# Interleaving two float32 tensors element by element along the last axis

A Trainium2 kernel in Tile, and a series of changes to it. Each change is traced through the code, then its result is given.

The kernel cuts each input into `n` = 8 tiles of [128, 8192] float32 and keeps two buffers each for `x`, `y` and the woven output. The sync queue loads the tiles, apart from the first `y` tile on the scalar queue; the vector engine copies each half tile of `x` to the even columns and of `y` to the odd columns of `ot[h]`, and the scalar queue stores each `ot[h]`. Load completions raise `xsem[b]` and `ysem[b]`, each of the four copies per tile raises `woven` by 1, and each store raises `osem[h]` by 16, so every buffer is reused only after a wait on its earlier reader. At the end the scalar engine clears the semaphores, and `kernel_body` moves the first load of each of the two queues into the opening block.

## The reference

~~~python
import numpy as np
def setup_inputs():
    batch, seq, dim = 32, 256, 1024
    return {
        "x": np.random.randn(batch, seq, dim).astype(np.float32),
        "y": np.random.randn(batch, seq, dim).astype(np.float32),
    }
def reference(x: np.ndarray, y: np.ndarray) -> np.ndarray:
    batch, seq, dim = x.shape
    result = np.zeros((batch, seq, dim * 2), dtype=np.float32)
    result[..., 0::2] = x
    result[..., 1::2] = y
    return result.astype(np.float32)
import numpy as _np_drawn
_drawn = setup_inputs
def setup_inputs():
    _np_drawn.random.seed(255864058)
    return _drawn()
~~~

## The kernel

This version passes the check below.

~~~python
import concourse.bass as bass
import concourse.tile as tile
from concourse import mybir
def _interleave(nc, x, y, out):
    P = 128
    W = 8192
    H = W // 2
    total = 1
    for s in x.shape:
        total *= s
    n = total // (P * W)
    assert n * P * W == total
    def rows(ap, names, k):
        flat = ap.rearrange("b s d -> (b s d)")
        return flat[k * names : (k + 1) * names].rearrange("(p w) -> p w", p=P)
    fp32 = mybir.dt.float32
    xt = [nc.alloc_sbuf_tensor(f"xt{b}", [P, W], fp32).ap() for b in (0, 1)]
    yt = [nc.alloc_sbuf_tensor(f"yt{b}", [P, W], fp32).ap() for b in (0, 1)]
    ot = [nc.alloc_sbuf_tensor(f"ot{b}", [P, W], fp32).ap() for b in (0, 1)]
    xsem = [nc.alloc_semaphore(f"xsem{b}") for b in (0, 1)]
    ysem = [nc.alloc_semaphore(f"ysem{b}") for b in (0, 1)]
    woven = nc.alloc_semaphore("woven")
    osem = [nc.alloc_semaphore(f"osem{b}") for b in (0, 1)]
    xs = [rows(x, P * W, k) for k in range(n)]
    ys = [rows(y, P * W, k) for k in range(n)]
    os_ = [rows(out, 2 * P * W, k) for k in range(n)]
    nc.sync.dma_start(out=xt[0], in_=xs[0]).then_inc(xsem[0], 16)
    nc.scalar.dma_start(out=yt[0], in_=ys[0]).then_inc(ysem[0], 16)
    for k in range(n):
        b = k % 2
        if k >= 2:
            nc.sync.wait_ge(woven, 4 * (k - 2) + 3)
        if k:
            nc.sync.dma_start(out=xt[b], in_=xs[k]).then_inc(xsem[b], 16)
        if k >= 2:
            nc.sync.wait_ge(woven, 4 * (k - 2) + 4)
        if k:
            nc.sync.dma_start(out=yt[b], in_=ys[k]).then_inc(ysem[b], 16)
    for k in range(n):
        b = k % 2
        for h in (0, 1):
            c = slice(h * H, (h + 1) * H)
            if h == 0:
                nc.vector.wait_ge(xsem[b], 16 * (k // 2 + 1))
            if k:
                nc.vector.wait_ge(osem[h], 16 * k)
            nc.vector.tensor_copy(out=ot[h][:, 0::2], in_=xt[b][:, c]).then_inc(woven, 1)
            if h == 0:
                nc.vector.wait_ge(ysem[b], 16 * (k // 2 + 1))
            nc.vector.tensor_copy(out=ot[h][:, 1::2], in_=yt[b][:, c]).then_inc(woven, 1)
    for k in range(n):
        for h in (0, 1):
            nc.scalar.wait_ge(woven, 4 * k + 2 * h + 2)
            nc.scalar.dma_start(
                out=os_[k][:, h * W : (h + 1) * W], in_=ot[h]
            ).then_inc(osem[h], 16)
    nc.scalar.wait_ge(osem[0], 16 * n)
    used = sorted(s.num for s in [*xsem, *ysem, woven, osem[0]])
    assert used == list(range(used[0], used[-1] + 1)), used
    nc.scalar.sem_clear(range(used[0], used[-1] + 1))
    nc.scalar.nop(nofuse=True).wait_op(osem[1], 16 * n, "sem-ge").then_inc(
        osem[1], -16 * n
    )
def kernel_body(tc, x, y, out):
    nc = tc.nc
    tc.close()
    tc.compile()
    _interleave(nc, x, y, out)
    blocks = nc.main_func.blocks
    for engine in (mybir.EngineType.SP, mybir.EngineType.Activation):
        opening = blocks[0].instructions
        at, moved = next(
            (b, i)
            for b in blocks[1:]
            for i in b.instructions
            if i.engine == engine and i.opcode == "DMACopy"
        )
        assert not (moved.sync_info and moved.sync_info.on_wait)
        body = at.instructions
        body.remove(moved)
        gate = next(
            n
            for n, i in enumerate(opening)
            if i.engine == engine and i.opcode == "Drain"
        )
        opening.insert(gate, moved)
        at.instructions = body
        blocks[0].instructions = opening
_INS = ['x', 'y']
_OUTS = [((32, 256, 2048), 'float32')]
def kernel(**inputs):
    import numpy as _np
    import concourse.bacc as _bacc
    import concourse.tile as _tile
    from concourse import mybir as _mybir
    from concourse.bass_utils import run_bass_kernel_spmd as _run
    nc = _bacc.Bacc("TRN2", target_bir_lowering=False, num_devices=1)
    arrays, args = {}, []
    for name in _INS:
        a = _np.ascontiguousarray(inputs[name])
        if a.dtype.kind in "iu":
            a = a.astype(_np.int64)
        arrays[f"in_{name}_dram"] = a
        args.append(nc.dram_tensor(f"in_{name}_dram", a.shape, _mybir.dt.from_np(a.dtype), kind="ExternalInput").ap())
    for i, (shape, dtype) in enumerate(_OUTS):
        dt = _mybir.dt.from_np(_np.dtype(dtype))
        args.append(nc.dram_tensor(f"out_{i}_dram", shape, dt, kind="ExternalOutput").ap())
    with _tile.TileContext(nc) as tc:
        kernel_body(tc, *args)
    r = _run(nc, [arrays], core_ids=[0])
    got = tuple(r.results[0][f"out_{i}_dram"] for i in range(len(_OUTS)))
    return got[0]
~~~

## The check

Each version is built for the chip and then run in the instruction-level simulator with its race detector on. The run must end, and the outputs must be finite and agree with the reference within bounds. A version can fail by a data race (a PSUM bank conflict among them), a semaphore race, a deadlock, NaN or inf, wrong values, a read of memory that it has not written, or a refusal by the build. The simulator fills memory that was never written with NaN and refuses most reads of bytes that still belong to an earlier tile. Tile gives a tile its slot at its first write; tiles of one tag take their slots in the order in which the code first writes them, while other ready work may be reordered; a deadlock over slots is found when the kernel is built.

## Change 1, to the kernel above

~~~diff
--- before.py
+++ after.py
@@ -34,8 +34,7 @@
             nc.sync.dma_start(out=xt[b], in_=xs[k]).then_inc(xsem[b], 16)
         if k >= 2:
             nc.sync.wait_ge(woven, 4 * (k - 2) + 4)
-        if k:
-            nc.sync.dma_start(out=yt[b], in_=ys[k]).then_inc(ysem[b], 16)
+        nc.sync.dma_start(out=yt[b], in_=ys[k]).then_inc(ysem[b], 16)
     for k in range(n):
         b = k % 2
         for h in (0, 1):
~~~

This change drops the `if k:` guard, so the sync queue also loads `ys[0]` into `yt[0]` at `k == 0`, beside the opening load on the scalar queue. Two things are to be checked: whether each `ysem[b]` threshold implies that the load its copies read has landed, and whether every write to `yt[0]` is ordered against the other accesses to it.

With 8 tiles, `ysem[0]` serves tiles 0, 2, 4 and 6, and the vector engine waits for 16, 32, 48 and 64. The opening scalar load and the new sync load each add 16 for the same `ys[0]`. The count therefore reaches 32 with `ys[2]` not yet loaded, and the wait at `k == 2` no longer covers its copies. That fault bites at the third tile.

The opening `nc.scalar.dma_start(out=yt[0], in_=ys[0])` writes all of `yt[0]`, and the sync load at `k == 0` writes the same bytes. No wait precedes the sync load, because both `woven` waits sit under `if k >= 2`. The Trainium skill's DMA page states that transfers are ordered only by waiting for the full completion count, and sync waits on `ysem[0]` nowhere.

Two writes of `yt[0]` are thus in flight unordered before any copy reads it, ahead of the third tile. Their values are equal, so harm on a chip comes from the count, but the race detector already meets the unordered writes.

Verdict: it fails with a data race.

Result: the version failed with a data race.

~~~text
RaceCondition: Single-core race (core 0)
WRITE(yt0) without proper synchronization with prior op WRITE(yt0) that updates ysem0 to 16, but this WRITE only waited on ysem0 >= 0. Both are SDMA packets (numbered per (queue, engine) ring, over the whole run, in the order their producers registered them): prior is packets on HWDGE queue of Activation (qActDynamicHW) engines 0,1,2,3,4,5,6,7,8,9,10,11,12,13,14,15 (#0 on engine 0); current is packets on HWDGE queue of SP (qSPDynamicHW) engines 0,1,2,3,4,5,6,7,8,9,10,11,12,13,14,15 (#1 on engine 0): different DMA queues, and nothing but a waited semaphore orders packets across queues. Remedy:  [cut]
[cut]
~~~

## Change 2, to the kernel above

~~~diff
--- before.py
+++ after.py
@@ -18,14 +18,15 @@
     yt = [nc.alloc_sbuf_tensor(f"yt{b}", [P, W], fp32).ap() for b in (0, 1)]
     ot = [nc.alloc_sbuf_tensor(f"ot{b}", [P, W], fp32).ap() for b in (0, 1)]
     xsem = [nc.alloc_semaphore(f"xsem{b}") for b in (0, 1)]
+    hsem = nc.alloc_semaphore("hsem")
     ysem = [nc.alloc_semaphore(f"ysem{b}") for b in (0, 1)]
     woven = nc.alloc_semaphore("woven")
     osem = [nc.alloc_semaphore(f"osem{b}") for b in (0, 1)]
     xs = [rows(x, P * W, k) for k in range(n)]
     ys = [rows(y, P * W, k) for k in range(n)]
     os_ = [rows(out, 2 * P * W, k) for k in range(n)]
-    nc.sync.dma_start(out=xt[0], in_=xs[0]).then_inc(xsem[0], 16)
-    nc.scalar.dma_start(out=yt[0], in_=ys[0]).then_inc(ysem[0], 16)
+    nc.sync.dma_start(out=xt[0][:, :H], in_=xs[0][:, :H]).then_inc(xsem[0], 16)
+    nc.scalar.dma_start(out=xt[0][:, H:], in_=xs[0][:, H:]).then_inc(hsem, 16)
     for k in range(n):
         b = k % 2
         if k >= 2:
@@ -34,14 +35,15 @@
             nc.sync.dma_start(out=xt[b], in_=xs[k]).then_inc(xsem[b], 16)
         if k >= 2:
             nc.sync.wait_ge(woven, 4 * (k - 2) + 4)
-        if k:
-            nc.sync.dma_start(out=yt[b], in_=ys[k]).then_inc(ysem[b], 16)
+        nc.sync.dma_start(out=yt[b], in_=ys[k]).then_inc(ysem[b], 16)
     for k in range(n):
         b = k % 2
         for h in (0, 1):
             c = slice(h * H, (h + 1) * H)
             if h == 0:
                 nc.vector.wait_ge(xsem[b], 16 * (k // 2 + 1))
+            elif k == 0:
+                nc.vector.wait_ge(hsem, 16)
             if k:
                 nc.vector.wait_ge(osem[h], 16 * k)
             nc.vector.tensor_copy(out=ot[h][:, 0::2], in_=xt[b][:, c]).then_inc(woven, 1)
@@ -55,10 +57,10 @@
                 out=os_[k][:, h * W : (h + 1) * W], in_=ot[h]
             ).then_inc(osem[h], 16)
     nc.scalar.wait_ge(osem[0], 16 * n)
-    used = sorted(s.num for s in [*xsem, *ysem, woven, osem[0]])
+    used = sorted(s.num for s in [*xsem, hsem, *ysem, woven, osem[0]])
     assert used == list(range(used[0], used[-1] + 1)), used
     nc.scalar.sem_clear(range(used[0], used[-1] + 1))
-    nc.scalar.nop(nofuse=True).wait_op(osem[1], 16 * n, "sem-ge").then_inc(
+    nc.tensor.nop(nofuse=True).wait_op(osem[1], 16 * n, "sem-ge").then_inc(
         osem[1], -16 * n
     )
 def kernel_body(tc, x, y, out):
~~~

This change splits the first `x` load over the sync and scalar queues, moves the first `y` load to sync, and moves the closing `nop` to the tensor engine. Two things are to be checked: whether the `xsem[0]` and `hsem` waits cover both halves of `xt[0]` before their copies, and whether the scalar clear and tensor reset follow every use of their semaphores.

The sync load fills `xt[0][:, :H]` and adds 16 to `xsem[0]`; the scalar load fills `xt[0][:, H:]` and adds 16 to `hsem`. The next adder to `xsem[0]` is the load of `k == 2`, held behind `woven` at 3, after both `x` copies of tile 0. So 16 on `xsem[0]` means the first half has landed, and `hsem`, with one adder, covers the second half before its copy. The moved `y` load is the first of four on `ysem[0]`, which still counts 16 to 64.

Scalar passes its wait for `woven` at 32 before its last store, then waits for `osem[0]` at 128. All 32 copies are then complete, and every wait of the vector engine on `xsem`, `hsem`, `ysem` and `osem[0]` stands ahead of one of them. Sync passed its last wait, 24, before the `ys[7]` load that the vector engine awaited. The clear follows every use.

The tensor `nop` touches only `osem[1]`, which is not in `used`. It waits for 128, which needs the eighth store and so `woven` at 32; the vector engine's last `osem[1]` wait, 112, lies earlier.

Verdict: it passes the check.

Result: the version passed the check.

## Change 3, on top of change 2

~~~diff
--- before.py
+++ after.py
@@ -14,55 +14,59 @@
         flat = ap.rearrange("b s d -> (b s d)")
         return flat[k * names : (k + 1) * names].rearrange("(p w) -> p w", p=P)
     fp32 = mybir.dt.float32
-    xt = [nc.alloc_sbuf_tensor(f"xt{b}", [P, W], fp32).ap() for b in (0, 1)]
-    yt = [nc.alloc_sbuf_tensor(f"yt{b}", [P, W], fp32).ap() for b in (0, 1)]
-    ot = [nc.alloc_sbuf_tensor(f"ot{b}", [P, W], fp32).ap() for b in (0, 1)]
+    pair = [nc.alloc_sbuf_tensor(f"pair{b}", [P, 2 * W], fp32).ap() for b in (0, 1)]
+    xt = [p[:, :W] for p in pair]
+    yt = [p[:, W:] for p in pair]
+    ot = nc.alloc_sbuf_tensor("ot", [P, 2 * W], fp32).ap()
     xsem = [nc.alloc_semaphore(f"xsem{b}") for b in (0, 1)]
     hsem = nc.alloc_semaphore("hsem")
     ysem = [nc.alloc_semaphore(f"ysem{b}") for b in (0, 1)]
     woven = nc.alloc_semaphore("woven")
-    osem = [nc.alloc_semaphore(f"osem{b}") for b in (0, 1)]
+    osem = nc.alloc_semaphore("osem")
+    last = nc.alloc_semaphore("last")
     xs = [rows(x, P * W, k) for k in range(n)]
     ys = [rows(y, P * W, k) for k in range(n)]
     os_ = [rows(out, 2 * P * W, k) for k in range(n)]
     nc.sync.dma_start(out=xt[0][:, :H], in_=xs[0][:, :H]).then_inc(xsem[0], 16)
     nc.scalar.dma_start(out=xt[0][:, H:], in_=xs[0][:, H:]).then_inc(hsem, 16)
+    def load(k):
+        b = k % 2
+        if k:
+            nc.sync.dma_start(out=xt[b], in_=xs[k]).then_inc(xsem[b], 16)
+        nc.sync.dma_start(out=yt[b], in_=ys[k]).then_inc(ysem[b], 16)
+    load(0)
+    load(1)
+    for k in range(n):
+        nc.sync.wait_ge(woven, 4 * k + 4)
+        src = ot if k < n - 1 else pair[n % 2]
+        nc.sync.dma_start(out=os_[k], in_=src).then_inc(
+            osem if k < n - 1 else last, 16
+        )
+        if k + 2 < n:
+            load(k + 2)
     for k in range(n):
         b = k % 2
-        if k >= 2:
-            nc.sync.wait_ge(woven, 4 * (k - 2) + 3)
-        if k:
-            nc.sync.dma_start(out=xt[b], in_=xs[k]).then_inc(xsem[b], 16)
-        if k >= 2:
-            nc.sync.wait_ge(woven, 4 * (k - 2) + 4)
-        nc.sync.dma_start(out=yt[b], in_=ys[k]).then_inc(ysem[b], 16)
-    for k in range(n):
-        b = k % 2
-        for h in (0, 1):
-            c = slice(h * H, (h + 1) * H)
-            if h == 0:
-                nc.vector.wait_ge(xsem[b], 16 * (k // 2 + 1))
-            elif k == 0:
-                nc.vector.wait_ge(hsem, 16)
-            if k:
-                nc.vector.wait_ge(osem[h], 16 * k)
-            nc.vector.tensor_copy(out=ot[h][:, 0::2], in_=xt[b][:, c]).then_inc(woven, 1)
-            if h == 0:
+        dst = ot if k < n - 1 else pair[n % 2]
+        nc.vector.wait_ge(xsem[b], 16 * (k // 2 + 1))
+        if k == 0:
+            nc.vector.wait_ge(hsem, 16)
+        elif k < n - 1:
+            nc.vector.wait_ge(osem, 16 * k)
+        else:
+            nc.vector.wait_ge(woven, 4 * k)
+        for first, half in ((0, xt[b]), (1, yt[b])):
+            if first:
                 nc.vector.wait_ge(ysem[b], 16 * (k // 2 + 1))
-            nc.vector.tensor_copy(out=ot[h][:, 1::2], in_=yt[b][:, c]).then_inc(woven, 1)
-    for k in range(n):
-        for h in (0, 1):
-            nc.scalar.wait_ge(woven, 4 * k + 2 * h + 2)
-            nc.scalar.dma_start(
-                out=os_[k][:, h * W : (h + 1) * W], in_=ot[h]
-            ).then_inc(osem[h], 16)
-    nc.scalar.wait_ge(osem[0], 16 * n)
-    used = sorted(s.num for s in [*xsem, hsem, *ysem, woven, osem[0]])
+            for h in (0, 1):
+                nc.vector.tensor_copy(
+                    out=dst[:, 2 * h * H + first : 2 * (h + 1) * H : 2],
+                    in_=half[:, h * H : (h + 1) * H],
+                ).then_inc(woven, 1)
+    nc.sync.wait_ge(osem, 16 * (n - 1))
+    used = sorted(s.num for s in [*xsem, hsem, *ysem, osem, woven])
     assert used == list(range(used[0], used[-1] + 1)), used
-    nc.scalar.sem_clear(range(used[0], used[-1] + 1))
-    nc.tensor.nop(nofuse=True).wait_op(osem[1], 16 * n, "sem-ge").then_inc(
-        osem[1], -16 * n
-    )
+    nc.sync.sem_clear(range(used[0], used[-1] + 1))
+    nc.sync.nop(nofuse=True).wait_op(last, 16, "sem-ge").then_inc(last, -16)
 def kernel_body(tc, x, y, out):
     nc = tc.nc
     tc.close()
~~~

This change packs `x` and `y` tiles into `pair`, weaves into one `ot`, stores whole tiles from sync, and weaves the last tile into `pair[n % 2]`. Two things are to be checked: whether all reads and loads of `pair[n % 2]` are finished before the last weave overwrites it, and whether each reuse of `ot` and `pair` waits for its previous readers.

`n` is 8, so the last tile, `k == 7`, reads `pair[1]` and weaves into `pair[0]`. The last load into `pair[0]` is `load(6)`, and the vector engine waits for `xsem[0]` and `ysem[0]` at 64 before the copies of `k == 6` that read those loads; `if k + 2 < n` admits no `load(8)`. Those copies raise `woven` to 28, and `nc.vector.wait_ge(woven, 4 * k)` waits for 28 at `k == 7`. All loads and all reads of `pair[0]` are finished before the weave writes it.

For `k` from 1 to 6, `nc.vector.wait_ge(osem, 16 * k)` requires that all `k` earlier stores have finished reading `ot`. Sync issues `load(k + 2)` only after `woven` reaches `4 * k + 4`, when the four copies of tile `k` have read `pair[k % 2]`. The last store waits for 32 and reads a fully written `pair[0]`.

At the close sync has itself passed `woven` at 32 and waits for `osem` at 112, the sum of seven stores, before the clear. `last`, raised only by the eighth store, is outside `used` and is reset after its own wait.

Verdict: it passes the check.

Result: the version passed the check.

## Change 4, on top of change 2

~~~diff
--- before.py
+++ after.py
@@ -56,10 +56,10 @@
             nc.scalar.dma_start(
                 out=os_[k][:, h * W : (h + 1) * W], in_=ot[h]
             ).then_inc(osem[h], 16)
-    nc.scalar.wait_ge(osem[0], 16 * n)
+    nc.tensor.wait_ge(osem[0], 16 * n)
     used = sorted(s.num for s in [*xsem, hsem, *ysem, woven, osem[0]])
     assert used == list(range(used[0], used[-1] + 1)), used
-    nc.scalar.sem_clear(range(used[0], used[-1] + 1))
+    nc.tensor.sem_clear(range(used[0], used[-1] + 1))
     nc.tensor.nop(nofuse=True).wait_op(osem[1], 16 * n, "sem-ge").then_inc(
         osem[1], -16 * n
     )
~~~

This change moves the final wait on `osem[0]` and the `sem_clear` from the scalar engine to the tensor engine. Two things are to be checked: whether the scalar engine has passed its last wait on `woven` before the tensor engine clears it, and whether every increment of the cleared semaphores is ordered before that clear.

Scalar's last wait is `4 * k + 2 * h + 2` at `k == 7`, `h == 1`, which is 32, and it guards the last store of `ot[1]`. Before the clear the tensor engine waits only for `osem[0]` at 128. The eighth store of `ot[0]` completes that count, and scalar issued it after `woven` reached 30. Nothing it waits for there shows that scalar has passed its wait for 32. In the version it starts from, the clear followed that wait in scalar's own program.

`woven` gets 32 increments, the last two from the copies of `k == 7`, `h == 1`. The wait on `osem[0]` covers the first 30 and no more. The store of `ot[0]` can finish while the vector engine is still weaving `ot[1]`, so the clear is unordered against increments 31 and 32.

These two increments precede the scalar wait that depends on them, so they are the first to conflict. If the clear lands at 30, `woven` climbs from 0 to 2, scalar never sees 32, and the last store is never issued.

Verdict: it fails with a semaphore race.

Result: the version failed with a semaphore race.

~~~text
SemaphoreRace: PE (I-208) clears semaphore 105:woven from 32 to 0 but is not ordered after these increments of it, which may then land after it:
  DVE (I-173) (incremented it to 31)
  DVE (I-174) (incremented it to 32)
~~~

## Change 5, on top of change 2

~~~diff
--- before.py
+++ after.py
@@ -35,7 +35,8 @@
             nc.sync.dma_start(out=xt[b], in_=xs[k]).then_inc(xsem[b], 16)
         if k >= 2:
             nc.sync.wait_ge(woven, 4 * (k - 2) + 4)
-        nc.sync.dma_start(out=yt[b], in_=ys[k]).then_inc(ysem[b], 16)
+        if k:
+            nc.sync.dma_start(out=yt[b], in_=ys[k]).then_inc(ysem[b], 16)
     for k in range(n):
         b = k % 2
         for h in (0, 1):
~~~

This change restores the `if k:` guard on the sync load of `yt[b]`, so that load is issued only from `k == 1` onward. Two things are to be checked: whether some DMA fills `yt[0]` with `ys[0]` before the first weave reads it, and whether `ysem[0]` can reach each threshold without depending on copies that wait for it.

In the version it starts from, the two opening loads both fill halves of `xt[0]`, and the sync load at `k == 0` was the one that put `ys[0]` into `yt[0]`. With `if k:` in front of it, no line loads `ys[0]`. The first DMA into `yt[0]` is now the one for `ys[2]`.

The vector engine still waits for `ysem[0]` at 16 before the first `y` copy of tile 0. The first adder to `ysem[0]` is the load at `k == 2` on sync. Ahead of it on the same queue stands `nc.sync.wait_ge(woven, 4 * (k - 2) + 3)`, a wait for 3.

The circle closes as follows. The vector engine copies the first half of `xt[0]`, which brings `woven` to 1, and stops for `ysem[0]`. Sync issues the loads of `k == 1` and stops for `woven` at 3. Scalar stops for `woven` at 2, so no store is issued, and the tensor `nop` never sees `osem[1]` rise. Vector needs sync's load and sync needs two more copies from vector, so neither advances.

Verdict: it deadlocks.

Result: the version deadlocked.

~~~text
DeadlockException: Deadlock detected!
simulate(): machine quiescent with 7 timeline(s) still parked — deadlock:
  Core 0: DVE waits for SP, SP waits for DVE.
  Core 0: DVE is stuck at I-114 (TensorCopy, kernel.py:53): ysem0 (Sem103) is 0 and must be >= 16. SP I-90 (DMACopy, kernel.py:39) would add 16, but comes 1 instruction after I-88, where SP is stuck; 2 more instructions would add to it.
  Core 0: SP is stuck at I-88 (DMACopy, kernel.py:35): woven (Sem105) is 1 and must be >= 3. DVE I-114 (TensorCopy, kernel.py:53) would add 1, but DVE is stuck at it; 30 more instructions would add to it.
  Core 0: ACT is stuck at I-175 (DMACopy, kernel.py:57): woven (Sem105) is 1 and must be >= 2. DVE I-114 (TensorCopy, kernel.py:53) would add 1, but DVE is stuck at it; 30 more instructions would add to it.
[cut]
~~~

## Change 6, on top of change 3

~~~diff
--- before.py
+++ after.py
@@ -62,10 +62,11 @@
                     out=dst[:, 2 * h * H + first : 2 * (h + 1) * H : 2],
                     in_=half[:, h * H : (h + 1) * H],
                 ).then_inc(woven, 1)
-    nc.sync.wait_ge(osem, 16 * (n - 1))
+    nc.scalar.wait_ge(osem, 16 * (n - 1))
+    nc.scalar.wait_ge(woven, 4 * n)
     used = sorted(s.num for s in [*xsem, hsem, *ysem, osem, woven])
     assert used == list(range(used[0], used[-1] + 1)), used
-    nc.sync.sem_clear(range(used[0], used[-1] + 1))
+    nc.scalar.sem_clear(range(used[0], used[-1] + 1))
     nc.sync.nop(nofuse=True).wait_op(last, 16, "sem-ge").then_inc(last, -16)
 def kernel_body(tc, x, y, out):
     nc = tc.nc
~~~

This change moves the closing `osem` wait and the `sem_clear` from sync to the scalar engine and adds a scalar wait for `woven` to reach `4 * n`. Two things are to be checked: whether the vector engine has passed all its waits on the cleared semaphores before the clear, and whether sync has passed its last wait on `woven` by then.

The vector engine waits on `xsem`, `hsem`, `ysem`, `osem` and, at `k == 7`, on `woven` at 28. Every one of these waits stands ahead of a copy that raises `woven`. With 8 tiles of 4 copies the total is 32, and scalar now waits for `4 * n`, which is 32. All copies are complete by then, so the vector engine has passed every wait on the cleared semaphores.

Sync's store loop waits for `4 * k + 4` on `woven`, and at `k == 7` that is also 32, in front of the last store. Scalar's `osem` wait for 112 needs only the seven stores of `k` from 0 to 6, which sync issued before it reached that wait. Scalar's own wait for 32 passes on the same count as sync's, and nothing makes one engine see it before the other.

Scalar can therefore see 32 and set `woven` back to 0 while sync is still waiting for 32. No copy remains to raise it again, so the last store would never be issued and `last` would stay at 0.

Verdict: it fails with a semaphore race.

Result: the version failed with a semaphore race.

~~~text
SemaphoreRace: Activation (I-174) clears semaphore 105:woven from 32 to 0 and is not ordered after SP (I-115)'s wait for it >= 32, which this update can make false again: on hardware the wait may pass before that, after it, or never.
~~~

## Change 7, on top of change 2

~~~diff
--- before.py
+++ after.py
@@ -42,8 +42,6 @@
             c = slice(h * H, (h + 1) * H)
             if h == 0:
                 nc.vector.wait_ge(xsem[b], 16 * (k // 2 + 1))
-            elif k == 0:
-                nc.vector.wait_ge(hsem, 16)
             if k:
                 nc.vector.wait_ge(osem[h], 16 * k)
             nc.vector.tensor_copy(out=ot[h][:, 0::2], in_=xt[b][:, c]).then_inc(woven, 1)
~~~

This change removes the vector engine's `hsem` wait before the second-half copy of `xt[0]` at `k == 0`. Two things are to be checked: whether the scalar queue's load of `xt[0][:, H:]` is still ordered before the copy that reads it, and whether the increments of `hsem` are ordered before `sem_clear`.

At `k == 0`, `h == 1`, the copy reads `xt[0][:, H:]`, columns 4096 to 8191. The scalar queue's opening load writes those columns and raises only `hsem`. Before this copy the vector engine has waited for `xsem[0]` at 16, raised by the sync load of columns 0 to 4095, and for `ysem[0]` at 16, raised by the sync load of `yt[0]`. Neither count includes the scalar load, `if k:` skips the `osem` wait at tile 0, and no wait on `hsem` is left. The copy can read the columns while the load is still writing them.

For the clear, the opening load stands ahead of all 16 stores on the scalar queue, and each transfer spans 128 partitions and so 16 engines. The Trainium skill's DMA page says a completion increment lands only after every earlier write from that engine, so `osem[0]` at 128 follows the increments of `hsem`.

The second place is not what decides. The unordered read of `xt[0]` comes in the first tile, where stale columns would be woven into `ot[1]`.

Verdict: it fails with a data race.

Result: the version failed with a data race.

~~~text
RaceCondition: Single-core race (core 0)
READ(xt0) without proper synchronization with prior op WRITE(xt0) that updates hsem to 16, but this READ only waited on hsem >= 0. The prior op is SDMA packets on HWDGE queue of Activation (qActDynamicHW) engines 0,1,2,3,4,5,6,7,8,9,10,11,12,13,14,15 (#0 on engine 0).
Prior Instruction I-84 : ACT DMACopy out=[dt.float32@xt0_set+4096:[[8192, 128], [1, 4096]]] in=[dt.float32@in_x_dram_set+4096:[[8192, 128], [1, 4096]]] queue=qActDynamicHW mode=Copy oob_is_err=True cce_op=AluOpType.bypass single_packet=False ant_dge_precooked=True  update:S[hsem]+=16
Current Instruction I-116 : DVE TensorCopy out=[dt.float32@ot1_set:[[8192, 128], [2, 4096]]] in=[dt.float32@xt0_set+4096:[[8192, 128], [1, 4096]]]  update:S[woven]++1
~~~
